# A change to a kernel

A Trainium2 kernel in raw Bass for eight cores. Each change is traced through the code before it is run; then its result is given, and at the end why.

## The inputs

From the reference program:

~~~python
D_MODEL = 1024
BATCH = 8
SEQ = 4096
DEPTH = 2
N_EVEN = (DEPTH + 1) // 2
N_ODD = DEPTH // 2
D_A = D_MODEL // 2
CONV_WIDTH = 31
CONV_PAD = CONV_WIDTH // 2
N_POOL = 4
POOL_WINDOWS = (2, 4, 8, 16)
D_B = D_MODEL // 2
G_POOL = D_B // N_POOL
N_FOURIER = 4
D_C = D_MODEL // 2
H_C = D_C // N_FOURIER
N_SGU = 4
D_D = D_MODEL // 2
H_D = D_D // N_SGU
CHUNK = 128
D_IN_EVEN = 2 * D_A + D_B
D_IN_ODD = D_C + 2 * D_D
D_MIX = D_A + D_B
D_FF = ((8 * D_MODEL // 3 + 255) // 256) * 256
EPS = 1e-6
kernel_name = "hybrid_conv_pool_fourier_sgu_encoder"
def setup_inputs(seed: int = 0) -> dict:
    key = jax.random.key(seed)
    ks = jax.random.split(key, 24)
    f32 = jnp.float32
    nrm = lambda k, shape, scale: jax.random.normal(k, shape, f32) * scale
    return {
        'x': jax.random.normal(ks[0], (BATCH, SEQ, D_MODEL), f32),
        'mix_norm_g': 1.0 + nrm(ks[1], (DEPTH, D_MODEL), 0.02),
        'ffn_norm_g': 1.0 + nrm(ks[2], (DEPTH, D_MODEL), 0.02),
        'ev_w_in': nrm(ks[3], (N_EVEN, D_MODEL, D_IN_EVEN), D_MODEL ** -0.5),
        'ev_conv_w': nrm(ks[4], (N_EVEN, CONV_WIDTH, D_A), CONV_WIDTH ** -0.5),
        'ev_conv_b': nrm(ks[5], (N_EVEN, D_A), 0.02),
        'ev_ln_g': 1.0 + nrm(ks[6], (N_EVEN, D_A), 0.02),
        'ev_ln_b': nrm(ks[7], (N_EVEN, D_A), 0.02),
        'ev_pool_w': nrm(ks[8], (N_EVEN, N_POOL, G_POOL, G_POOL), G_POOL ** -0.5),
        'ev_pool_scale': 1.0 + nrm(ks[9], (N_EVEN, N_POOL, G_POOL), 0.02),
        'ev_w_out': nrm(ks[10], (N_EVEN, D_MIX, D_MODEL), D_MIX ** -0.5),
        'od_w_in': nrm(ks[11], (N_ODD, D_MODEL, D_IN_ODD), D_MODEL ** -0.5),
        'od_fourier_w': nrm(ks[12], (N_ODD, N_FOURIER, H_C, H_C), H_C ** -0.5),
        'od_v_ln_g': 1.0 + nrm(ks[13], (N_ODD, N_SGU, H_D), 0.02),
        'od_v_ln_b': nrm(ks[14], (N_ODD, N_SGU, H_D), 0.02),
        'od_spatial_w': nrm(ks[15], (N_ODD, N_SGU, CHUNK, CHUNK), CHUNK ** -0.5),
        'od_spatial_b': 1.0 + nrm(ks[16], (N_ODD, N_SGU, CHUNK), 0.02),
        'od_w_out': nrm(ks[17], (N_ODD, D_MIX, D_MODEL), D_MIX ** -0.5),
        'ffn_w_gate': nrm(ks[18], (DEPTH, D_MODEL, D_FF), D_MODEL ** -0.5),
        'ffn_w_up': nrm(ks[19], (DEPTH, D_MODEL, D_FF), D_MODEL ** -0.5),
        'ffn_w_down': nrm(ks[20], (DEPTH, D_FF, D_MODEL), D_FF ** -0.5),
        'final_norm_g': 1.0 + nrm(ks[21], (D_MODEL,), 0.02),
    }
~~~

## The kernel

This version passes the check below. Parts that the changes do not touch are left out, as marked.

~~~python
import numpy as np
from contextlib import ExitStack
import concourse.bass as bass
import concourse.mybir as mybir
from concourse.bass_utils import run_bass_kernel_spmd
F32 = mybir.dt.float32
BF16 = mybir.dt.bfloat16
AF = mybir.ActivationFunctionType
ALU = mybir.AluOpType
S = 4096
D = 1024
DFF = 2816
NT = S // 128
NJ = DFF // 128
EPS = 1e-6
NSLOT = 4
class Eng:
    def __init__(self, es, nc, eng, name):
        self.e = eng
        self.name = name
        self.sem = es.enter_context(nc.semaphore("es_" + name))
        self.cnt = 0
        self.seen = {}
    def wait(self, sem, val):
        k = id(sem)
        if self.seen.get(k, 0) >= val:
            return
        self.e.wait_ge(sem, val)
        self.seen[k] = val
    def sig(self, ins):
        self.cnt += 1
        ins.then_inc(self.sem, 1)
        return (self.sem, self.cnt)
class Dep:
    def __init__(self):
        self.w = {}
        self.r = {}
        self.key = None
        self.dead = False
def put(d, ev):
    k = id(ev[0])
    if k not in d or d[k][1] < ev[1]:
        d[k] = ev
class K:
    def __init__(self, es, nc):
# ... lines 46 to 53 left out
        self.ps = es.enter_context(nc.psum_tensor("ps", [128, 8, 512], F32))
        self.psd = [Dep() for _ in range(8)]
# ... lines 56 to 63 left out
    def take(self, key, lo, hi):
        d = Dep()
        d.key = key
        for (l, h, o) in self.spans:
            if l < hi and lo < h:
                o.dead = True
                for ev in list(o.w.values()) + list(o.r.values()):
                    put(d.r, ev)
        self.spans.append((lo, hi, d))
        return d
    def buf(self, name, off, shape, dt, n=None):
        sz = 2 if dt == BF16 else 4
        fs = int(np.prod(shape)) * sz
        self.uid += 1
        assert self.base + off + fs * (n or 1) <= self.end, name
        full = [128] + ([n] if n else []) + list(shape)
        t = self.nc.alloc_sbuf_tensor_at("%s_%d" % (name, self.uid), full, dt, offset=self.base + off,
                                          align_bytes=16)
        deps = []
        old = list(self.spans)
        for i in range(n or 1):
            lo, hi = off + i * fs, off + (i + 1) * fs
            d = Dep()
            d.key = (name, i)
            for (l, h, o) in old:
                if l < hi and lo < h:
                    o.dead = True
                    for ev in list(o.w.values()) + list(o.r.values()):
                        put(d.r, ev)
            self.spans.append((lo, hi, d))
            deps.append(d)
        return t, (deps if n else deps[0])
    def lazy(self, name, off, shape, dt, n, parts=None):
        fs = int(np.prod(shape)) * (2 if dt == BF16 else 4)
        self.uid += 1
        t = self.nc.alloc_sbuf_tensor_at("%s_%d" % (name, self.uid), [128, n] + list(shape), dt,
                                         offset=self.base + off, align_bytes=16)
        return t, Lazy(self, name, off, fs, parts)
    def split(self, d, n):
        out = []
        lo, hi = [(l, h) for (l, h, o) in self.spans if o is d][0]
        for i in range(n):
            x = Dep()
            x.key = d.key + (i,)
            x.r = dict(d.r)
            self.spans.append((lo, hi, x))
            out.append(x)
        return out
    def _pre(self, eng, reads, writes, addw=()):
        assert not any(d.dead for d in list(reads) + list(writes) + list(addw)), "bytes given away"
        for d in reads:
            for ev in d.w.values():
                eng.wait(*ev)
        for d in writes:
            for ev in list(d.w.values()) + list(d.r.values()):
                eng.wait(*ev)
        for d in addw:
            for ev in d.r.values():
                eng.wait(*ev)
    def _post(self, ev, reads, writes, addw=()):
        for d in reads:
            put(d.r, ev)
        for d in writes:
            d.w = {id(ev[0]): ev}
            d.r = {}
        for d in addw:
            put(d.w, ev)
    def op(self, eng, fn, reads=(), writes=(), addw=()):
        self._pre(eng, reads, writes, addw)
        ev = eng.sig(fn(eng.e))
        self._post(ev, reads, writes, addw)
        return ev
    def mm(self, mms, reads=(), writes=(), addw=()):
        self._pre(self.pe, reads, writes, addw)
        extra = []
        ins = None
        for m in mms:
            o, l, r, st, sp = m[:5]
            if len(m) > 5:
                self._pre(self.pe, m[5], ())
                extra += m[5]
            ins = self.nc.tensor.matmul(o, lhsT=l, rhs=r, start=st, stop=sp)
        ev = self.pe.sig(ins)
        self._post(ev, list(reads) + extra, writes, addw)
        return ev
    def dma(self, q, pairs, reads=(), writes=(), addw=(), own=None, transpose=False):
        self._pre(q, reads, writes, addw)
        own = own or (list(writes) + list(addw))[0]
        key = (q.name, own.key)
        if key not in self.dmas:
            self.nsem += 1
            self.dmas[key] = [self.es.enter_context(self.nc.semaphore("ds%d" % self.nsem)), 0]
        s = self.dmas[key]
        for (o, i) in pairs:
            ins = q.e.dma_start(out=o, in_=i, transpose=True) if transpose else q.e.dma_start(out=o, in_=i)
            s[1] += 16
            ins.then_inc(s[0], 16)
        ev = (s[0], s[1])
        self._post(ev, reads, writes, addw)
        return ev
    def banks(self, n=1):
        if n == 2 and self.bank_ptr % 2:
            self.bank_ptr += 1
        b = self.bank_ptr % self.nb
        self.bank_ptr += n
        return b
    def barrier(self):
        evs = [(e.sem, e.cnt) for e in self.engs if e.cnt] + [tuple(s) for s in self.dmas.values()]
        for e in self.engs:
            for ev in evs:
                e.wait(*ev)
class Lazy:
    def __init__(self, k, name, off, fs, parts):
        self.k, self.name, self.off, self.fs, self.parts = k, name, off, fs, parts
        self.d = {}
    def __getitem__(self, i):
        if i not in self.d:
            d = self.k.take((self.name, i), self.off + i * self.fs, self.off + (i + 1) * self.fs)
            self.d[i] = self.k.split(d, self.parts) if self.parts else d
        return self.d[i]
KB = 1024
NAT = 16 * (np.arange(128) % 8) + np.arange(128) // 8
def runs(a, n=512):
    a = np.asarray(a).reshape(128, -1, n)
    return np.ascontiguousarray(a.transpose(1, 0, 2))
def make_consts():
# ... lines 190 to 209 left out
    c["mask"] = np.tile(np.eye(8), (16, 1)).astype(np.float32)
# ... lines 211 to 227 left out
IN_SHAPES = {
# ... lines 229 to 246 left out
def run_pipeline(n, stages, extra=None):
    mx = max(sk for sk, _ in stages)
    for i in range(n + mx):
        for sk, fn in stages:
            t = i - sk
            if 0 <= t < n:
                fn(t)
        if extra is not None:
            extra(i)
def build():
    nc = bass.Bass("TRN2", target_bir_lowering=False)
    T = {n: nc.dram_tensor(n, s, F32, kind="ExternalInput").ap() for n, s in IN_SHAPES.items()}
    out = nc.dram_tensor("out", [NT, 128, D], F32, kind="ExternalOutput").ap()
    xres = nc.dram_tensor("xres", [NT, 128, D], F32, kind="Internal").ap()
    xr1 = nc.dram_tensor("xr1", [NT, 128, D], F32, kind="Internal").ap()
    xnat = nc.dram_tensor("xnat", [NT, 128, D], F32, kind="Internal").ap()
    hdr = nc.dram_tensor("hdr", [NT, 128, D], BF16, kind="Internal").ap()
    pdr = nc.dram_tensor("pdr", [NT, 128, 512], BF16, kind="Internal").ap()
    by_phase = lambda a: a.rearrange("(f t) (q p) d -> f p (t q) d", f=2, p=16)
    cdr = nc.dram_tensor("cdr", [S, 512], BF16, kind="Internal").ap()
    with ExitStack() as es:
        k = K(es, nc)
        pe, act, dve, pool, sp = k.engs
        ps, psd = k.ps, k.psd
        BIG, d_BIG1 = k.buf("BIG", 0, [8, 128], BF16, NT)
        dB = [k.split(d, 2) for d in d_BIG1]
# ... lines 273 to 287 left out
        def rr(key, n):
            i = rrc.get(key, 0)
            rrc[key] = i + 1
            return i % n
        def load_gbc(idx, off, psum):
            t, d = k.buf("gbc", off, [D], F32)
            k.dma(sp, [(t[:], T["norm_g"][idx])], writes=[d])
            if not psum:
                o, wr = t[:], [d]
            else:
                o, wr = ps[:, 6:8, :].rearrange("p b n -> p (b n)"), [psd[6], psd[7]]
            return (o, wr), lambda: k.op(dve, lambda e: e.tensor_scalar(
                out=o, in0=t[:], scalar1=float(np.sqrt(D)), scalar2=None, op0=ALU.mult), reads=[d], writes=wr)
        class Ring:
            def __init__(self, slots):
                self.s = slots
                self.n = 0
            def next(self):
                self.n += 1
                return self.s[(self.n - 1) % len(self.s)]
        def ring(name, off, shape, dt, n):
            t, d = k.buf(name, off, shape, dt, n)
            return Ring([(t[:, i], d[i]) for i in range(n)])
        def rstd(o, i, wide, reads, d):
            m = i.shape[-1]
            ec = epsd[:] if wide else cst_[:, 1, 0:m]
            k.op(pool, lambda e: e.tensor_tensor(out=o, in0=i, in1=ec, op=ALU.add), reads=reads + [d_epsd, d_cst_],
                 writes=[d])
            k.op(pool, lambda e: e.tensor_tensor(out=o, in0=o, in1=cst_[:, 0, 0:m], op=ALU.pow), writes=[d])
        class Norm:
            def __init__(self, gbc, hb):
                self.gbc, self.d_gbc = gbc or (None, None)
                self.hb = hb
                self.st = {}
            def stat(self, t, ap, dep):
                s = rr("ss", 8)
                h, d_h = self.hb.next()
                self.st[t] = [s, ap, dep, h, d_h]
                k.op(act, lambda e: e.activation(out=h, in_=ap, func=AF.Square, accum_out=ssb[:, s, :]),
                     reads=[dep], writes=[d_h, d_ss[s]])
                rstd(ssb[:, s, :], ssb[:, s, :], True, [], d_ss[s])
            def scale(self, t):
                s, ap, dep, h, d_h = self.st[t]
                k.op(dve, lambda e: e.scalar_tensor_tensor(out=h, in0=ap, scalar=ssb[:, s, :],
                                                           in1=self.gbc, op0=ALU.mult, op1=ALU.mult),
                     reads=[dep, d_ss[s]] + self.d_gbc, writes=[d_h])
            def tr(self, t):
                h, d_h = self.st[t][3:]
                k.dma(sp, [(BIG[:, t, :, :], h)], reads=[d_h], writes=dB[t], transpose=True)
            def tr_pe(self, t, ident, d_ident, eng=1):
                h, d_h = self.st[t][3:]
                b = k.banks(2)
                pv = ps[:, b:b + 2, :].rearrange("p b (k q) -> p (b k) q", q=128)
                k.mm([(pv[:, kk, :], h[:, kk * 128:(kk + 1) * 128], ident[:], True, True) for kk in range(8)],
                     reads=[d_h, d_ident], writes=[psd[b], psd[b + 1]])
                evac(eng, BIG[:, t, :, :], pv, [psd[b], psd[b + 1]], dB[t])
            def store(self, t):
                h, d_h = self.st[t][3:]
                k.dma(sp, [(by_phase(hdr)[t // 16, t % 16], h)], reads=[d_h], addw=[d_hdr[t // 16]], own=d_h)
        def dma_runs(q, o, i, **kw):
            return k.dma(q, [(o.rearrange("p (b n) -> p b n", n=512), i.rearrange("b p n -> p b n"))], **kw)
        def h_tr(t):
            k.dma(sp, [(BIG[:, t, :, :], hdr[t])], reads=[d_hdr[t // 16]], writes=dB[t], transpose=True)
        def evac(which, o, i, reads, writes=(), addw=()):
            if which == 0:
                k.op(act, lambda e: e.activation(out=o, in_=i, func=AF.Copy), reads=reads, writes=writes, addw=addw)
            else:
                k.op(dve, lambda e: e.tensor_copy(out=o, in_=i), reads=reads, writes=writes, addw=addw)
        def load_w_in(name, off):
            w, d = k.buf("w_in", off, [8, 512], BF16, 3)
            for i in range(3):
                k.dma(pool, [(w[:, i, :, :], T[name][i].rearrange("k p n -> p k n"))], writes=[d[i]])
            return w, d
        def load_w_out(name, off):
            w, d = k.buf("w_out", off, [D], BF16, 8)
            for i in (4, 6, 0, 2):
                dma_runs(pool, w[:, i:i + 2, :].rearrange("p k n -> p (k n)"),
                         T[name][i:i + 2].rearrange("k b p n -> (k b) p n"), writes=d[i:i + 2])
            return w, d
        class Weights:
            def __init__(self, l, off):
                self.l = l
                self.n = 0
                self.w, self.d = k.buf("wgu", off, [2, 8, 128], BF16, NSLOT)
            def fetch(self, upto):
                while self.n < min(upto, 4 * NJ):
                    s = self.n % NSLOT
                    dma_runs(pool, self.w[:, s].rearrange("p a b c -> p (a b c)"), T["ffn_wgu"][self.l, self.n % NJ],
                             writes=[self.d[s]])
                    self.n += 1
        class OutProj:
            def __init__(self, nrm, wo, d_wo, src, src_dep, dst, dst_dep, xr):
                self.nrm, self.wo, self.d_wo = nrm, wo, d_wo
                self.src, self.src_dep, self.dst, self.dst_dep = src, src_dep, dst, dst_dep
                self.xr = xr
                self.st = {}
            def load(self, t):
                x, d = self.xr.next()
                self.st[t] = [x, d, None]
                k.dma(sp, [(x, self.src(t))], reads=[self.src_dep[t]] if self.src_dep else [], writes=[d])
            def mm(self, t, part=None):
                if self.st[t][2] is None:
                    self.st[t][2] = k.banks(2)
                b = self.st[t][2]
                order = (4, 5, 6, 7, 0, 1, 2, 3)
                sel = order if part is None else order[4 * part:4 * part + 4]
                hs = [0, 1] if part is None else [part]
                for nh in range(2):
                    k.mm([(ps[:, b + nh, :], BIG[:, t, kk, :], self.wo[:, kk, nh * 512:(nh + 1) * 512], kk == 4, kk == 3,
                           [self.d_wo[kk]]) for kk in sel],
                         reads=[dB[t][0 if h else 1] for h in hs],
                         **({"addw": [psd[b + nh]]} if part == 1 else {"writes": [psd[b + nh]]}))
            def add(self, t):
                x, d, b = self.st[t]
                k.op(dve, lambda e: e.tensor_tensor(out=x, in0=x, in1=ps[:, b:b + 2, :].rearrange("p b n -> p (b n)"),
                                                    op=ALU.add), reads=[psd[b], psd[b + 1]], writes=[d])
                k.dma(sp, [(self.dst[t], x)], reads=[d], writes=[self.dst_dep[t]], own=d)
                self.nrm.stat(t, x, d)
        def ffn(l, W, op, nrm, gfin, xr, src, src_dep, bg=None, pre_down3=None, bgd=None, wdt=None, wd_at=None, pro=None):
# ... lines 407 to 410 left out
            for c in range(4):
                st = {}
                def up(j, tg):
                    s = (c * NJ + j) % NSLOT
                    t0 = c * 8 + tg * 4
# ... lines 416 to 427 left out
                def s_load(i):
                    t = c * 8 + i
                    x, d = xr.next()
                    st[i] = [x, d, None]
                    k.dma(sp, [(x, src[t])], reads=[src_dep[t]], writes=[d])
                def s_mm(i):
                    b = k.banks(2)
                    st[i][2] = b
                    for nh in range(2):
                        k.mm([(ps[:, b + nh, :], gT[:, j, i * 128:(i + 1) * 128], wd[:, j, nh * 512:(nh + 1) * 512],
                               j == 0, j == NJ - 1, [d_gT2[j][i // 4], d_wd[j]]) for j in range(NJ)],
                             writes=[psd[b + nh]])
# ... lines 440 to 539 left out
        def x_at(t):
            return (xin2[:, t - 4], d_xin2[t - 4]) if 4 <= t < 8 else (xin[:, t % 4], d_xin[t % 4])
# ... lines 542 to 546 left out
        w_in, d_w1 = k.buf("w_in", 108 * KB, [8, 512], BF16, 3)
        WP, WA, WG = 0, 1, 2
        d_w = [k.split(d, 2) for d in d_w1]
# ... lines 550 to 555 left out
        def n_load(t):
            x, d = x_at(t)
            k.dma(sp, [(x, T["x"][t])], reads=[] if t < 2 else d_w[WP] if t < 6 else [d_w[WA][0]], writes=[d])
        for t in range(1, 8):
            n_load(t)
        b = k.banks(1)
        k.mm([(ps[:, b, :], warm[:, 0:128], warm[:], True, True) for _ in range(26)], reads=[d_warm], writes=[psd[b]])
        hb3, hb2 = ring("hb", 148 * KB, [D], BF16, 3), ring("hb2", 98 * KB, [D], BF16, 2)
        nrm = Norm(gbc0, Ring(hb3.s + hb2.s))
        UTP = 288
# ... lines 566 to 577 left out
        def late_consts(t):
            if t == 5:
                dma_runs(pool, band[:].rearrange("p a b c -> p (a b c)"), T["band"], writes=[d_band])
            if t == 9:
                dma_runs(pool, wsh[:].rearrange("p a b -> p (a b)"), T["ev_conv"], writes=[d_wsh])
            if t == 12:
                k.dma(pool, [(maskf[:], T["mask"])], writes=[d_mask])
                k.dma(pool, [(brow[0:1, :], T["ev_conv_b"])], writes=[d_brow])
                k.dma(pool, [(pwT[:], T["ev_pool_wT"])], writes=[d_pwT])
                k.dma(act, [(evec[:], T["ev_vec"])], writes=[d_evec])
                for v in (0, 272):
                    k.op(pool, lambda e: e.memset(UT[:, :, :, v:v + 16], 0.0), addw=[x for d in d_UT for x in d])
        def n_stat(t):
            nrm.stat(t, *x_at(t))
        def n_tr(t):
            if t < 8:
                nrm.tr_pe(t, ident, d_ident)
            else:
                nrm.tr(t)
        def p_proj(t):
            b = k.banks(1)
            k.mm([(ps[:, b, :], BIG[:, t, kk, :], w_in[:, WP, kk, :], kk == 0, kk == 7) for kk in range(8)],
                 reads=d_w[WP] + dB[t], writes=[psd[b]])
            r = rr("pst", 2)
            evac(0, pst[:, r, :], ps[:, b, :], [psd[b]], [d_pst[r]])
            k.dma(act, [(by_phase(pdr)[t // 16, t % 16], pst[:, r, :])], reads=[d_pst[r]], addw=[d_pdr[t // 16]],
                  own=d_pst[r])
        def ag(t):
            hf, p = divmod(t, 16)
            bl = []
            for w in (WG, WA):
                b = k.banks(1)
                bl.append(b)
                k.mm([(ps[:, b, :], BIG[:, t, kk, :], w_in[:, w, kk, :], kk == 0, kk == 7) for kk in range(8)],
                     reads=d_w[w] + dB[t], writes=[psd[b]])
            s = rr("sg", 2)
            k.op(act, lambda e: e.activation(out=sg[:, s, :], in_=ps[:, bl[0], :], func=AF.Sigmoid),
                 reads=[psd[bl[0]]], writes=[d_sg[s]])
            k.op(dve, lambda e: e.tensor_tensor(out=U[:, hf, :, p, :],
# ... lines 617 to 619 left out
        def ag_half(t, h):
            bl = []
            for w in (WG, WA):
                b = k.banks(1)
                bl.append(b)
                k.mm([(ps[:, b, 0:256], BIG[:, t, kk, :], w_in[:, w, kk, 256 * h:256 * h + 256], kk == 0, kk == 7)
                      for kk in range(8)], reads=[d_w[w][h]] + dB[t], writes=[psd[b]])
            s = rr("sg", 2)
            k.op(act, lambda e: e.activation(out=sg[:, s, 0:256], in_=ps[:, bl[0], 0:256], func=AF.Sigmoid),
                 reads=[psd[bl[0]]], writes=[d_sg[s]])
            k.op(dve, lambda e: e.tensor_tensor(out=U[:, 0, 32 * h:32 * h + 32, t, :],
# ... lines 631 to 633 left out
        def u_tr(hf, i):
            k.dma(sp, [(UT[:, i, :, 16 + 128 * hf:144 + 128 * hf],
                        U[:, hf, 8 * i:8 * i + 8, :, :].rearrange("q g p c -> q (g p c)"))],
                  reads=[d_U[hf]], addw=[d_UT[i][hf]], transpose=True)
        def pool_bank(tg, g):
            b = k.banks(1)
            mms = []
            rd = {}
            for ti in range(4):
                t = tg * 4 + ti
                srcs = []
                if t > 0:
                    srcs.append((t - 1, 3))
                srcs.append((t, 1 if t == 0 else (2 if t == NT - 1 else 0)))
                if t < NT - 1:
                    srcs.append((t + 1, 4))
                for si, (tt, v) in enumerate(srcs):
                    mms.append((ps[:, b, ti * 128:(ti + 1) * 128], p_at(tt)[0][:, g * 128:(g + 1) * 128],
                                band[:, g, v, :], si == 0, si == len(srcs) - 1))
                    rd[tt] = p_at(tt)[1]
            k.mm(mms, reads=[d_band] + list(rd.values()), writes=[psd[b]])
            f = tg // 4
            q0 = (tg % 4) * 32
            evac(g % 2, BIG[:, 16 * f:16 * f + 16, 4 + g, q0:q0 + 32].rearrange("p o (t q) -> p o t q", t=4),
                 ps[:, b, :].rearrange("p (t o q) -> p o t q", t=4, q=8),
                 [psd[b]], addw=[dB[t][1] for t in range(16 * f, 16 * f + 16)])
        pbuf = {}
        def p_at(t):
            return pbuf[t]
        def p_load(lo, hi, off):
            t_, d_ = k.buf("p_sb%d" % lo, off, [512], BF16, hi - lo)
            for t in range(lo, hi):
                pbuf[t] = (t_[:, t - lo], d_[t - lo])
            for t in range(lo, hi, 4):
                n = min(4, hi - t)
                k.dma(sp, [(t_[:, t - lo:t - lo + n], pdr[t:t + n].rearrange("t p d -> p t d"))],
                      reads=[d_pdr[t // 16], d_pdr[(t + n - 1) // 16]], writes=d_[t - lo:t - lo + n])
# ... lines 671 to 678 left out
        def norm_step():
            i = ni[0]
            ni[0] += 1
            if 8 <= i + 2 < NT:
                n_load(i + 2)
            if 0 <= i - 3 < NT:
                n_tr(i - 3)
            if 0 <= i - 1 < NT:
                nrm.scale(i - 1)
            if i < NT:
                n_stat(i)
        for fn, t in jobs:
            if fn == p_proj:
                while ni[0] < min(t + 5 if t < 6 else t + 8, NT + 3):
                    norm_step()
            fn(t)
            if fn == ag:
                late_consts(t)
            if fn == ag and 16 <= t < 24:
                u_tr(0, t - 16)
            if fn == ag and t == 25:
                p_load(0, 15, 132 * KB)
        W0, d_W0 = k.buf("Wc", 96 * KB, [4, 48, 8], BF16)
# ... lines 702 to 709 left out
        def wgen(i):
            w = Wc[i % 2]
            k.op(dve, lambda e: e.tensor_tensor(
                out=w[:].rearrange("p g j c -> p (g j) c"),
                in0=wsh[:, 4 * i:4 * i + 4, :].rearrange("p g j -> p (g j)").unsqueeze(2).to_broadcast([128, 192, 8]),
                in1=maskf[:].unsqueeze(1).to_broadcast([128, 192, 8]), op=ALU.mult),
                reads=[d_wsh, d_mask], writes=[d_Wc[i % 2]])
        def conv(i):
            for blk in range(2):
                b = k.banks(1)
                mms = [(ps[:, b, :], onesr[0:1, :].to_broadcast([1, 128]),
                        brow[0:1, 32 * i:32 * i + 32].rearrange("o (g c) -> o g c", c=8).unsqueeze(2)
                        .to_broadcast([1, 4, 16, 8]), True, False)]
                for gl in range(4):
                    for dq in range(3):
                        c0 = 15 + dq + 128 * blk
                        mms.append((ps[:, b, gl * 128:(gl + 1) * 128], UT[:, i // 2, 4 * (i % 2) + gl, c0:c0 + 128],
                                    Wc[i % 2][:, gl, dq * 16:(dq + 1) * 16, :], False,
                                    gl == 3 and dq == 2))
                k.mm(mms, reads=[d_brow, d_onesr, d_Wc[i % 2], d_UT[i // 2][0], d_UT[i // 2][1]], writes=[psd[b]])
                evac(0, z[blk][:, :, 32 * i:32 * i + 32].rearrange("q o (g c) -> q g o c", c=8),
                     ps[:, b, :].rearrange("q (g o c) -> q g o c", g=4, c=8), [psd[b]], addw=d_z[blk])
# ... lines 732 to 735 left out
        def ln_stat(n):
            t0, t1 = groups[n]
            r = n % 2
            for t in range(t0, t1):
                k.op(dve, lambda e: e.bn_stats(out=bst[:, 0, t - t0, :], in_=z[t // 16][:, t % 16, :]),
                     reads=[d_z[t // 16][t % 16]], addw=[d_bst[0]])
            for i in range(t1 - t0):
                k.op(dve, lambda e: e.bn_aggr(out=mv[:, r, i, :], in_=bst[:, 0, i, :]), reads=[d_bst[0]],
                     addw=[d_mv[r]])
            m = t1 - t0
            rstd(rs[:, r, 0, 0:m], mv[:, r, 0:m, 1], False, [d_mv[r]], d_rs[r])
        def ln_norm(n):
# ... lines 748 to 753 left out
            for t in range(t0, t1):
                if t < 16:
                    v, d_v = vn.next()
                else:
                    v, d_v = vn_at(t)
                k.op(act, lambda e: e.activation(out=v, in_=z[t // 16][:, t % 16, :], func=AF.Identity,
                                                 scale=rs[:, r, 0, t - t0:t - t0 + 1],
                                                 bias=rs[:, r, 1, t - t0:t - t0 + 1]),
# ... lines 762 to 764 left out
        def vn_at(t):
            return (BIG[:, t + 1, 0:4, :].rearrange("p c q -> p (c q)"), dB[t + 1][0]) if t < NT - 1 else vn31
        def vn_tr(t):
            v, d_v = vn_at(t)
            k.dma(sp, [(BIG[:, t, 0:4, :], v)], reads=[d_v], writes=[dB[t][0]], transpose=True)
        lnv = {}
        LN_PE = 8
        def ln_silu(n):
            t0, t1 = groups[n]
            if n < LN_PE:
                b = k.banks(2)
                for t in range(t0, t1):
                    v, d_v = lnv[t]
                    k.mm([(ps[:, b + t - t0, c * 128:(c + 1) * 128], v[:, c * 128:(c + 1) * 128], ident[:], True, True)
                          for c in range(4)], reads=[d_v, d_ident], writes=[psd[b + t - t0]])
                for c in range(4):
                    k.op(act, lambda e: e.activation(out=BIG[:, t0:t1, c, :], in_=ps[:, b:b + 2, c * 128:(c + 1) * 128],
                                                     func=AF.Silu, scale=evec[:, 0, c:c + 1], bias=evec[:, 1, c:c + 1]),
                         reads=[d_evec, psd[b], psd[b + 1]], addw=[dB[t][0] for t in range(t0, t1)])
                return
            for c in range(4):
                k.op(act, lambda e: e.activation(out=BIG[:, t0:t1, c, :], in_=BIG[:, t0:t1, c, :], func=AF.Silu,
                                                 scale=evec[:, 0, c:c + 1], bias=evec[:, 1, c:c + 1]),
                     reads=[d_evec], writes=[dB[t][0] for t in range(t0, t1)])
        def wfold(g):
            b = k.banks(2)
            for nh in range(2):
                k.mm([(ps[:, b + nh, :], pwT[:, g, :], wo[:, 4 + g, nh * 512:(nh + 1) * 512], True, True)],
                     reads=[d_pwT, d_wo[4 + g]], writes=[psd[b + nh]])
            for nh in range(2):
                evac(nh, wo[:, 4 + g, nh * 512:(nh + 1) * 512], ps[:, b + nh, :], [psd[b + nh]],
                     **({"writes": [d_wo[4 + g]]} if nh == 0 else {"addw": [d_wo[4 + g]]}))
        wgen(0)
        wgen(1)
        for tg in range(8):
            for g in range(4):
                pool_bank(tg, g)
        z0, d_z0 = k.buf("z0", 64 * KB, [512], F32, 16)
        z1, d_z1 = k.buf("z1", 120 * KB, [512], F32, 16)
# ... lines 804 to 830 left out
        def prologue(op, npre, loaded, feed):
# ... lines 832 to 837 left out
            for t in range(npre):
                op.mm(t, 0)
            feed(-1)
            def scale(t):
                op.nrm.scale(t)
                if t + len(op.xr.s) < 8:
                    op.load(t + len(op.xr.s))
                if t < 3:
                    op.nrm.tr(t)
            for i in range(7):
                op.mm(i, 1 if i < npre else None)
                if i >= 5:
                    op.nrm.tr_pe(i - 2, ident, d_ident, 0)
# ... lines 851 to 854 left out
            def pro(j, after):
# ... lines 856 to 861 left out
                if j == 0:
                    op.mm(7)
                    op.add(7)
                if j == 2:
# ... lines 866 to 894 left out
        k.nb = 8
        k.op(act, lambda e: e.activation(out=silw[:, 0:2], in_=silw[:, 0:2], func=AF.Silu), writes=[d_silw])
        pro = prologue(op, 2, 2, feed0)
        hbr = ring("hb", 196 * KB, [D], BF16, 2)
# ... lines 899 to 901 left out
        def pre1():
            w1["w"], w1["d"] = load_w_in("od_w_in", 160 * KB)
        def bg0(c, j):
            if c == 2 and 3 <= j < 19:
                h_tr(j - 3)
            if c:
                return
# ... lines 909 to 925 left out
        def bgd0(c, i):
            if c == 0:
                for t in range(16 + 3 * (i - 1), min(19 + 3 * (i - 1), NT)):
                    if t >= 16:
                        vn_tr(t)
                if i >= 5 and i % 2 == 1 and i < 9:
                    ln_silu(8 + (i - 5) // 2)
                if i >= 9:
                    ln_silu(8 + i - 7)
        ffn(0, Wf, op, nrm2, None, xr, xres, d_xres, bg0, pre1, bgd=bgd0, wd_at=wd_at, pro=pro)
        w_in, d_w = w1["w"], w1["d"]
        k.nb = 8
        cst, d_cst = k.buf("cst", 144 * KB, [512], BF16, 4)
        d_cdr = Dep()
        ctm, d_ctm = k.buf("ctm", 64 * KB, [32, 512], BF16)
        gcs, d_gcs = k.buf("gcs", 96 * KB, [2, 32, 128], BF16)
        m3, d_m3 = k.buf("m3", 112 * KB, [4, 6, 128], BF16)
        vln, d_vln = k.buf("vln", 118 * KB, [512], F32)
        o = 122 * KB
        swT, d_swT = k.buf("swT", o, [4, 128], BF16)
        fw, d_fw = k.buf("fw", o + 1024, [4, 128], BF16)
        cs128, d_cs = k.buf("cs128", o + 2048, [2, 128], BF16)
        f32m, d_f32 = k.buf("f32m", o + 2560, [128], BF16)
        sbrow, d_sbrow = k.buf("sbrow", o + 2816, [512], BF16)
        blT, d_blT = k.buf("blT", o + 3840, [128], BF16)
        sel8, d_sel8 = k.buf("sel8", o + 4096, [512], BF16)
        sb8, d_sb8 = k.buf("sb8", o + 5120, [512], BF16)
        onesc, d_onesc = k.buf("onesc", o - 2048, [8], BF16)
        vt, d_vt = k.buf("vt", 128 * KB, [512], F32, 8)
        uT, d_uT = k.buf("uT", 184 * KB, [4, 512], BF16, 3)
        d_uT4 = [k.split(d, 4) for d in d_uT]
        vn, d_vn = k.buf("vn", 196 * KB, [512], BF16, 6)
        bst, d_bst = k.buf("bst", sm, [4, 6], F32, 4)
        mv, d_mv = k.buf("mv", sm + 384, [4, 4, 2], F32, 2)
        rs, d_rs = k.buf("rs", sm + 640, [2, 4, 4], F32, 2)
        d_rs4 = [k.split(d, 4) for d in d_rs]
        k.op(dve, lambda e: e.memset(onesc[:], 1.0), writes=[d_onesc])
        def od_consts(i):
            if i == 10:
                k.dma(pool, [(cs128[:], T["cs128"])], writes=[d_cs])
                k.dma(pool, [(fw[:], T["od_fourier_w"])], writes=[d_fw])
                k.dma(pool, [(f32m[:], T["f32m"])], writes=[d_f32])
            if i == 13:
                k.dma(pool, [(swT[:], T["od_spatial_wT"])], writes=[d_swT])
                k.dma(pool, [(sel8[0:8, :], T["sel8"])], writes=[d_sel8])
                k.dma(pool, [(sb8[0:8, :], T["od_spatial_b"])], writes=[d_sb8])
                k.dma(pool, [(blT[0:8, :], T["od_vln_b"])], writes=[d_blT])
                k.dma(act, [(vln[:], T["od_vln"])], writes=[d_vln])
        def c_proj(t):
            b = k.banks(1)
            k.mm([(ps[:, b, :], BIG[:, t, kk, :], w_in[:, 0, kk, :], kk == 0, kk == 7) for kk in range(8)],
                 reads=[d_w[0]] + dB[t], writes=[psd[b]])
            evac(0, cst[:, t % 4, :], ps[:, b, :], [psd[b]], [d_cst[t % 4]])
            k.dma(act, [(cdr[t * 128:(t + 1) * 128, :], cst[:, t % 4, :])], reads=[d_cst[t % 4]], addw=[d_cdr],
                  own=d_cst[t % 4])
        for t in range(16):
            c_proj(t)
            h_tr(16 + t)
            od_consts(t)
        sc = 1.0 / np.sqrt(4096.0 * 128.0)
        def od_setup():
            for h in range(4):
                b = k.banks(1)
                k.mm([(ps[:, b, 0:128], cs128[:, 0, :], fw[:, h, :], True, True),
                      (ps[:, b, 128:256], cs128[:, 1, :], fw[:, h, :], True, True)],
                     reads=[d_cs, d_fw], writes=[psd[b]])
                for sl, src_, sgn in ((0, 0, 1), (1, 1, -1), (2, 1, 1), (3, 0, 1), (4, 1, -1), (5, 0, -1)):
                    k.op(act, lambda e: e.activation(out=m3[:, h, sl, :], in_=ps[:, b, src_ * 128:(src_ + 1) * 128],
                                                     func=AF.Copy, scale=float(sgn * sc)),
                         reads=[psd[b]], addw=[d_m3])
            b = k.banks(1)
            k.mm([(ps[0:8, b, :], onesc[:], swT[:], True, True)], reads=[d_onesc, d_swT], writes=[psd[b]])
            k.op(dve, lambda e: e.tensor_tensor(out=sbrow[0:8, :], in0=ps[0:8, b, :], in1=sel8[0:8, :], op=ALU.mult),
                 reads=[psd[b], d_sel8], writes=[d_sbrow])
            k.op(dve, lambda e: e.tensor_tensor(out=sbrow[0:8, :], in0=sbrow[0:8, :], in1=sb8[0:8, :], op=ALU.add),
                 reads=[d_sb8], writes=[d_sbrow])
        def u_proj(tg):
            r = tg % 3
            for c in range(4):
                b = k.banks(1)
                k.mm([(ps[:, b, :], w_in[:, 1, kk, c * 128:(c + 1) * 128], BIG[:, 4 * tg:4 * tg + 4, kk, :], kk == 0,
                       kk == 7) for kk in range(8)],
                     reads=[d_w[1]] + [x for t in range(4 * tg, 4 * tg + 4) for x in dB[t]], writes=[psd[b]])
                k.op(act, lambda e: e.activation(out=uT[:, r, c, :], in_=ps[:, b, :], func=AF.Gelu),
                     reads=[psd[b]], writes=[d_uT4[r][c]])
        def v_proj(t):
            b = k.banks(1)
            k.mm([(ps[:, b, :], BIG[:, t, kk, :], w_in[:, 2, kk, :], kk == 0, kk == 7) for kk in range(8)],
                 reads=[d_w[2]] + dB[t], writes=[psd[b]])
            k.op(act, lambda e: e.activation(out=vt[:, t % 8, :], in_=ps[:, b, :], func=AF.Gelu),
                 reads=[psd[b]], writes=[d_vt[t % 8]])
        def v_stat(t):
            tg, ti = divmod(t, 4)
            r = tg % 2
            for h in range(4):
                k.op(dve, lambda e: e.bn_stats(out=bst[:, ti, h, :], in_=vt[:, t % 8, h * 128:(h + 1) * 128]),
                     reads=[d_vt[t % 8]], addw=[d_bst[ti]])
            for h in range(4):
                k.op(dve, lambda e: e.bn_aggr(out=mv[:, r, ti, h, :], in_=bst[:, ti, h, :]),
                     reads=[d_bst[ti]], addw=[d_mv[r]])
        def v_rs1(t):
            tg, ti = divmod(t, 4)
            r = tg % 2
            rstd(rs[:, r, 0, ti], mv[:, r, ti, :, 1], False, [d_mv[r]], d_rs4[r][ti])
        def v_norm(t):
            tg, ti = divmod(t, 4)
            r = tg % 2
            for h in range(4):
                k.op(dve, lambda e: e.tensor_scalar(out=vt[:, t % 8, h * 128:(h + 1) * 128],
                                                    in0=vt[:, t % 8, h * 128:(h + 1) * 128],
                                                    scalar1=mv[:, r, ti, h, 0:1], scalar2=rs[:, r, 0, ti, h:h + 1],
                                                    op0=ALU.subtract, op1=ALU.mult),
                     reads=[d_vt[t % 8], d_mv[r], d_rs4[r][ti]], writes=[d_vt[t % 8]])
            k.op(pool, lambda e: e.tensor_tensor(out=vn[:, t % 6, :], in0=vt[:, t % 8, :], in1=vln[:],
                                                 op=ALU.mult), reads=[d_vt[t % 8], d_vln], writes=[d_vn[t % 6]])
        def sv(t):
            tg, ti = divmod(t, 4)
            r = tg % 3
            b = k.banks(1)
            mms = [(ps[:, b, :], blT[0:8, :], sbrow[0:8, :], True, False)]
            for h in range(4):
                mms.append((ps[:, b, h * 128:(h + 1) * 128], vn[:, t % 6, h * 128:(h + 1) * 128], swT[:, h, :], False,
                            h == 3))
            k.mm(mms, reads=[d_vn[t % 6], d_swT, d_sbrow, d_blT], writes=[psd[b]])
            k.op(dve, lambda e: e.tensor_tensor(out=BIG[:, t, 4:8, :], in0=ps[:, b, :].rearrange("p (h q) -> p h q", h=4),
                                                in1=uT[:, r, :, ti * 128:(ti + 1) * 128], op=ALU.mult),
                 reads=[psd[b]] + d_uT4[r], writes=[dB[t][1]])
        nev = [0]
        fev = [(0, 0)]
        def ev2(o, i, reads, writes=(), addw=()):
            nev[0] += 1
            evac(fev[0][nev[0] % 2], o, i, reads, writes, addw)
        def f_s1(h, gs=range(0, 32, 4)):
            for g0 in gs:
                b = k.banks(1)
                k.mm([(ps[:, b, i * 128:(i + 1) * 128],
                       ctm[:, g0 + i, h * 128:(h + 1) * 128],
                       f32m[:], True, True) for i in range(4)],
                     reads=[d_ctm, d_f32], writes=[psd[b]])
                ev2(A[:, :, g0 * 4:(g0 + 4) * 4].rearrange("p r (i j) -> p i r j", i=4),
                    ps[:, b, :].rearrange("p (i r j) -> p i r j", i=4, j=4), [psd[b]], [d_A[g0 // 4]])
        def f_mix(h, bs=range(0, 32, 2)):
            for b0 in bs:
                b = k.banks(1)
                mms = []
                for i in range(2):
                    f = b0 + i
                    o = ps[:, b, i * 256:(i + 1) * 256]
                    fr = f if f <= 16 else 32 - f
                    one = f in (0, 16)
                    mms.append((o, A[:, fr, :], m3[:, h, 0:2, :], True, one))
                    if not one:
                        mms.append((o, A[:, 16 + fr, :], m3[:, h, 2:4, :] if f < 16 else m3[:, h, 4:6, :], False, True))
                k.mm(mms, reads=d_A + [d_m3], writes=[psd[b]])
                ev2(Y[:, b0 // 2], ps[:, b, :].rearrange("p (b d) -> p b d", b=2), [psd[b]], [d_Y[b0 // 2]])
        def f_gcs(h):
            for b0 in range(0, 32, 4):
                b = k.banks(1)
                mms = []
                for i in range(4):
                    y = Y[:, (b0 + i) // 2, i % 2, :]
                    mms.append((ps[:, b, i * 128:(i + 1) * 128], y[:, 0:128], gcs[:, 0, b0 + i, :], True, False))
                    mms.append((ps[:, b, i * 128:(i + 1) * 128], y[:, 128:256], gcs[:, 1, b0 + i, :], False, True))
                k.mm(mms, reads=[d_Y[b0 // 2], d_Y[b0 // 2 + 1], d_gcs], writes=[psd[b]])
                ov = BIG[:, :, h, :].rearrange("d t (a b) -> d t a b", b=32)[:, :, :, b0:b0 + 4]
                ev2(ov, ps[:, b, :].rearrange("d (b t a) -> d t a b", b=4, a=4), [psd[b]],
                    addw=[dB[t][0] for t in range(NT)])
        def f_first(n):
            if n < 4:
                f_s1(0, range(8 * n, 8 * n + 8, 4))
            else:
                f_mix(0, range(8 * (n - 4), 8 * (n - 4) + 8, 2))
        def f_gcs_part(h, b0):
            b = k.banks(1)
            mms = []
            for i in range(4):
                y = Y[:, (b0 + i) // 2, i % 2, :]
                mms.append((ps[:, b, i * 128:(i + 1) * 128], y[:, 0:128], gcs[:, 0, b0 + i, :], True, False))
                mms.append((ps[:, b, i * 128:(i + 1) * 128], y[:, 128:256], gcs[:, 1, b0 + i, :], False, True))
            k.mm(mms, reads=[d_Y[b0 // 2], d_Y[b0 // 2 + 1], d_gcs], writes=[psd[b]])
            ov = BIG[:, :, h, :].rearrange("d t (a b) -> d t a b", b=32)[:, :, :, b0:b0 + 4]
            ev2(ov, ps[:, b, :].rearrange("d (b t a) -> d t a b", b=4, a=4), [psd[b]],
                addw=[dB[t][0] for t in range(NT)])
        for i in range(NT):
            if i == 4:
                od_setup()
            if i == 8:
                for t in range(16, NT):
                    c_proj(t)
                k.dma(sp, [(ctm[:].rearrange("p g c -> p (g c)"), cdr.rearrange("(p g) c -> p (g c)", g=32))],
                      reads=[d_cdr], writes=[d_ctm])
                A, d_A1 = k.buf("A", 160 * KB, [32, 128], BF16)
                d_A = k.split(d_A1, 8)
                Y, d_Y = k.buf("Y", 144 * KB, [2, 256], BF16, 16)
            if i in (12, 14):
                dma_runs(pool, gcs[:, (i - 12) // 2].rearrange("p a b -> p (a b)"), T["gcs"][(i - 12) // 2],
                         **{"writes" if i == 12 else "addw": [d_gcs]})
            if i % 4 == 0:
                u_proj(i // 4)
            v_proj(i)
            if i >= 5:
                sv(i - 5)
            if i >= 14 and i % 2 == 0 and i < 30:
                f_first((i - 14) // 2)
            if i >= 1:
                v_stat(i - 1)
                v_rs1(i - 1)
            if i >= 3:
                v_norm(i - 3)
        v_stat(NT - 1)
        v_rs1(NT - 1)
        v_norm(NT - 3)
        v_norm(NT - 2)
        for n in range(8):
            f_gcs_part(0, 4 * n)
            if n in (0, 2, 4):
                sv(NT - 5 + n // 2)
            if n == 0:
                v_norm(NT - 1)
        sv(NT - 2)
        fev[0] = (0, 1)
        f_s1(1)
        sv(NT - 1)
        wo, d_wo = load_w_out("od_w_out", 168 * KB)
        gbc3, gscale3 = load_gbc(3, 202 * KB, True)
        f_mix(1)
        k.nb = 6
        for h in range(1, 4):
            if h < 3:
                f_s1(h + 1)
            f_gcs(h)
            if h < 3:
                f_mix(h + 1)
            if h == 1:
                gscale3()
                wdt = k.lazy("wd", 108 * KB, [D], BF16, NJ)
                for j in range(10, 18):
                    dma_runs(pool, wdt[0][:, j, :], T["ffn_wd"][1, j], writes=[wdt[1][j]])
            if h == 2:
                xpt, d_xpt = k.buf("xp", 72 * KB, [D], F32, 4)
                for i in range(4):
                    k.dma(sp, [(xpt[:, i], xnat[i])], reads=[d_xnat[0]], writes=[d_xpt[i]])
        Wf = Weights(1, 152 * KB)
        xr3, d_xr3 = k.buf("xr", 184 * KB, [D], F32, 3)
        slots = [(xr3[:, i], d_xr3[i]) for i in range(3)]
        xr = Ring(slots)
        xpro = Ring([(xpt[:, i], d_xpt[i]) for i in range(4)] + slots)
        hbp = ring("hbp", 88 * KB, [D], BF16, 4)
        op = OutProj(Norm(gbc3, hbp), wo, d_wo, lambda t: xnat[t], [d_xnat[t // 16] for t in range(NT)], xr1, d_xr1,
                     xpro)
        def feed1(i):
            if i in (0, 3):
                Wf.fetch(2 + 2 * (i // 3))
            if i == 99:
                op.nrm.hb = hbr
        pro = prologue(op, 0, 4, feed1)
        hbr = ring("hb", 196 * KB, [D], BF16, 2)
        gfin, gsf = load_gbc(4, 200 * KB, False)
        def bg1(c, j):
            if c == 0 and j == 14:
                gsf()
        ffn(1, Wf, op, None, gfin, xr, xr1, d_xr1, bg1, wdt=wdt,
# ... lines 1188 to 1190 left out
def _rep(v, n=128):
    return np.ascontiguousarray(np.broadcast_to(np.asarray(v, np.float32).reshape(1, -1), (n, v.size)))
# ... lines 1193 to 1197 left out
    def win(w, order):
        v = f(w)[0].reshape(8, 128, 3, 512)[:, :, order]
        return np.ascontiguousarray(v.transpose(2, 0, 1, 3))
# ... lines 1201 to 1230 left out
_NC_CACHE = {}
# ... lines 1232 to 1246 left out
~~~

## The check

Each version is built for the chip and then run in the instruction-level simulator with its race detector on. The run must end, and the outputs must be finite and agree with the reference within bounds. A version can fail by a data race, a semaphore race, a deadlock, NaN or inf, wrong values, a read of memory that it has not written, or a refusal by the build. The simulator fills memory that was never written with NaN and refuses most reads of bytes that still belong to an earlier tile.

## Change 1, to the kernel above

~~~diff
--- before.py
+++ after.py
@@ -978,10 +978,6 @@
             evac(0, cst[:, t % 4, :], ps[:, b, :], [psd[b]], [d_cst[t % 4]])
             k.dma(act, [(cdr[t * 128:(t + 1) * 128, :], cst[:, t % 4, :])], reads=[d_cst[t % 4]], addw=[d_cdr],
                   own=d_cst[t % 4])
-        for t in range(16):
-            c_proj(t)
-            h_tr(16 + t)
-            od_consts(t)
         sc = 1.0 / np.sqrt(4096.0 * 128.0)
         def od_setup():
             for h in range(4):
@@ -999,15 +995,14 @@
                  reads=[psd[b], d_sel8], writes=[d_sbrow])
             k.op(dve, lambda e: e.tensor_tensor(out=sbrow[0:8, :], in0=sbrow[0:8, :], in1=sb8[0:8, :], op=ALU.add),
                  reads=[d_sb8], writes=[d_sbrow])
-        def u_proj(tg):
+        def u_quarter(tg, c):
             r = tg % 3
-            for c in range(4):
-                b = k.banks(1)
-                k.mm([(ps[:, b, :], w_in[:, 1, kk, c * 128:(c + 1) * 128], BIG[:, 4 * tg:4 * tg + 4, kk, :], kk == 0,
-                       kk == 7) for kk in range(8)],
-                     reads=[d_w[1]] + [x for t in range(4 * tg, 4 * tg + 4) for x in dB[t]], writes=[psd[b]])
-                k.op(act, lambda e: e.activation(out=uT[:, r, c, :], in_=ps[:, b, :], func=AF.Gelu),
-                     reads=[psd[b]], writes=[d_uT4[r][c]])
+            b = k.banks(1)
+            k.mm([(ps[:, b, :], w_in[:, 1, kk, c * 128:(c + 1) * 128], BIG[:, 4 * tg:4 * tg + 4, kk, :], kk == 0,
+                   kk == 7) for kk in range(8)],
+                 reads=[d_w[1]] + [x for t in range(4 * tg, 4 * tg + 4) for x in dB[t]], writes=[psd[b]])
+            k.op(act, lambda e: e.activation(out=uT[:, r, c, :], in_=ps[:, b, :], func=AF.Gelu),
+                 reads=[psd[b]], writes=[d_uT4[r][c]])
         def v_proj(t):
             b = k.banks(1)
             k.mm([(ps[:, b, :], BIG[:, t, kk, :], w_in[:, 2, kk, :], kk == 0, kk == 7) for kk in range(8)],
@@ -1106,27 +1101,38 @@
             ov = BIG[:, :, h, :].rearrange("d t (a b) -> d t a b", b=32)[:, :, :, b0:b0 + 4]
             ev2(ov, ps[:, b, :].rearrange("d (b t a) -> d t a b", b=4, a=4), [psd[b]],
                 addw=[dB[t][0] for t in range(NT)])
+        sv_next = [0]
+        def sv_upto(n):
+            while sv_next[0] < n:
+                sv(sv_next[0])
+                sv_next[0] += 1
+        for i in range(8):
+            c_proj(i)
+            h_tr(16 + i)
+            od_consts(i + 8)
         for i in range(NT):
-            if i == 4:
+            if i == 3:
                 od_setup()
-            if i == 8:
-                for t in range(16, NT):
-                    c_proj(t)
+            if i < 8:
+                c_proj(8 + i)
+                h_tr(24 + i)
+            elif i < 16:
+                c_proj(2 * i)
+                c_proj(2 * i + 1)
+            if i == 15:
                 k.dma(sp, [(ctm[:].rearrange("p g c -> p (g c)"), cdr.rearrange("(p g) c -> p (g c)", g=32))],
                       reads=[d_cdr], writes=[d_ctm])
                 A, d_A1 = k.buf("A", 160 * KB, [32, 128], BF16)
                 d_A = k.split(d_A1, 8)
                 Y, d_Y = k.buf("Y", 144 * KB, [2, 256], BF16, 16)
-            if i in (12, 14):
-                dma_runs(pool, gcs[:, (i - 12) // 2].rearrange("p a b -> p (a b)"), T["gcs"][(i - 12) // 2],
-                         **{"writes" if i == 12 else "addw": [d_gcs]})
-            if i % 4 == 0:
-                u_proj(i // 4)
+            if i in (16, 18):
+                dma_runs(pool, gcs[:, (i - 16) // 2].rearrange("p a b -> p (a b)"), T["gcs"][(i - 16) // 2],
+                         **{"writes" if i == 16 else "addw": [d_gcs]})
+            u_quarter(i // 4, i % 4)
             v_proj(i)
-            if i >= 5:
-                sv(i - 5)
-            if i >= 14 and i % 2 == 0 and i < 30:
-                f_first((i - 14) // 2)
+            sv_upto(i - 4)
+            if i >= 20 and i % 2 == 0:
+                f_first((i - 20) // 2)
             if i >= 1:
                 v_stat(i - 1)
                 v_rs1(i - 1)
@@ -1134,18 +1140,20 @@
                 v_norm(i - 3)
         v_stat(NT - 1)
         v_rs1(NT - 1)
+        f_first(6)
         v_norm(NT - 3)
+        sv_upto(NT - 4)
+        f_first(7)
         v_norm(NT - 2)
+        v_norm(NT - 1)
+        sv_upto(NT - 3)
         for n in range(8):
             f_gcs_part(0, 4 * n)
-            if n in (0, 2, 4):
-                sv(NT - 5 + n // 2)
-            if n == 0:
-                v_norm(NT - 1)
-        sv(NT - 2)
+            if n in (1, 4):
+                sv_upto(sv_next[0] + 1)
         fev[0] = (0, 1)
         f_s1(1)
-        sv(NT - 1)
+        sv_upto(NT)
         wo, d_wo = load_w_out("od_w_out", 168 * KB)
         gbc3, gscale3 = load_gbc(3, 202 * KB, True)
         f_mix(1)
~~~

### Trace

1. Hunks in diff order.
   - The loop `c_proj(t); h_tr(16 + t); od_consts(t)` for t 0..15 is removed (buffers cst, cdr, BIG 16..31, the constants).
   - `u_proj(tg)` becomes `u_quarter(tg, c)`: one bank and one uT[r, c] per call.
   - A counter `sv_next` with `sv_upto(n)` is added. A new loop over i 0..7 calls `c_proj(i)`, `h_tr(16 + i)`, `od_consts(i + 8)`.
   - In the main loop `od_setup` moves from i=4 to 3. `c_proj` is spread over i 0..15, and the rest of `h_tr` over i 0..7.
   - The ctm load and the A and Y allocations move from i=8 to 15. The gcs loads move from i=12, 14 to 16, 18.
   - `f_first` starts at i=20 instead of 14, and calls 6 and 7 fall after the loop.
   - The tail reorders `v_norm` and `sv` around `f_gcs_part(0, ·)`.

2. Coverage of `c_proj` and `h_tr`. The first loop gives c_proj 0..7 and h_tr 16..23. Main trips 0..7 give `c_proj(8 + i)` = 8..15 and `h_tr(24 + i)` = 24..31. Trips 8..15 give 2i and 2i+1: 16, 17 at i=8; 22, 23 at i=11; 30, 31 at i=15. All 32 tiles are projected once. c_proj(16) at i=8 follows h_tr(16) from the first loop, and c_proj(24) at i=12 follows h_tr(24) at i=0. Its reads `dB[t]` make the PE wait for the transpose's full count. BIG 0..15 comes from `h_tr(j - 3)` in `bg0`, j 3..18, as before.

3. Constants. `od_consts(i + 8)` takes 8..15, so branch 10 runs at i=2 and branch 13 at i=5. Every destination buffer is allocated above. `od_setup` at i=3 reads d_cs, d_fw, d_swT, d_sel8 and d_sb8, all written by DMAs emitted in the first loop. Is m3 or sbrow used too early? The first sv is at i=5 and the first f_mix at i=28. Order closes through d_sbrow and d_m3.

4. Can A or Y be allocated while their bytes are needed? w_in starts at 160 KB with 8 KB per slice, so slice 0 is 160..168. `A` is 32·128·2 = 8 KB at 160..168 and kills d_w[0], whose only reader is `c_proj`. At i=15 the `elif i < 16` branch emits c_proj(30) and c_proj(31) before `if i == 15`, so no later `_pre` meets a dead d_w[0]. Slice 1 begins at 168, and the strict `l < hi` test leaves it alive for `u_quarter`. Y is 16·1 KB at 144..160 and kills cst (144..148), again used only by c_proj. `buf` copies the old writers and readers into `d.r`, and `split` copies them on, so the first A evacuation waits for the PE readers of the weights, and Y for the cst stores.

5. Does the ctm load see all of cdr? c_proj stores with `addw=[d_cdr], own=d_cst[t % 4]`: four semaphores, eight stores each, final count 128. A slot's next evacuation writes d_cst and so waits for the previous store; no two stores share a semaphore in flight. `put` keeps the highest count for each, and the SP load waits for all four at 128. The Trainium skill says that only the full DMA count means the data landed, and each wait here is such a multiple. Closed by `reads=[d_cdr]`.

6. gcs halves. At i=16, `(i - 16) // 2` is 0 with "writes"; at i=18 it is 1 with "addw". d_gcs ends at count 32 on one semaphore, and the first wait seeing it comes in `f_gcs_part` after both, at 32. No reader takes the intermediate 16.

7. uT with quarters. The old call wrote all four c at i=4tg; quarter c now runs at i=4tg+c. Does sv(4tg) read a quarter not yet written? `sv_upto(i - 4)` at trip i emits sv(i-5), so sv(4tg) is emitted at 4tg+5, after c=3 at 4tg+3. For tg=0: quarters at 0..3, sv(0) at 5. Its reads cover all `d_uT4[r]`. Reuse: tg=3 takes slot 0 at i=12..15, while sv(3), the last reader of tg=0, is emitted at i=8. For tg=7 the quarters run at 28..31, before sv(28) in the tail; they reuse slot 1, last read by sv(19) at i=24.

8. BIG overwrites. sv(t) replaces channels 4:8 of tile t at trip t+5. Late quarters of that group are the suspicion: tile 4tg is still needed at i=4tg+3, before 4tg+5. v_proj(t) is at t. c_proj(16) is at 8, against sv(16) at 21; c_proj(31) at 15. `writes=[dB[t][1]]` makes DVE wait for those readers. `f_gcs_part` writes channel 0 after the loop, when every projection has been emitted, and its addw waits for the readers in dB[t][0].

9. vn, six slots, and vt, eight slots. v_norm(t) at trip t+3 overwrites t-6, whose sv is emitted at t-1. v_proj(t) overwrites vt of t-8, last read by v_norm(t-8) at trip t-5. Loop end: i=31 gives sv(26) and v_norm(28). Tail: v_norm(29) takes slot 5 (old 23), sv(27), v_norm(30) slot 0 (old 24), v_norm(31) slot 1 (old 25), sv(28). Then n=1 gives sv(29), n=4 gives sv(30), and `sv_upto(NT)` gives sv(31). Every sv runs once, after its v_norm.

10. `f_first`. Trips 20, 22, 24, 26 run n=0..3, filling A groups 0..7 by g0 = 0, 4, ..., 28. Trips 28 and 30 run n=4, 5 (b0 0..6, 8..14); the tail runs n=6, 7 (b0 16..22, 24..30). Y slots 0..15 are complete before `f_gcs_part(0, 0)`. f_mix reads d_A and m3; A is complete at n=3. `f_s1(1)` rewrites A after all f_mix(0), with a wait on its readers.

11. Statistics. v_stat, v_rs1 and v_norm keep their distances (i-1, i-1, i-3); only v_norm(31) moves ahead of `f_gcs_part(0, 0)`. Its mv[1] and rs inputs come from v_stat(31) and v_rs1(31), already emitted. No later v_stat touches mv.

12. PSUM. Every bank that the changed calls use is taken by `k.banks` and guarded by psd between engines. The call counts are unchanged (32 c, 5 setup, 32 u, 32 v, 32 sv, the same Fourier calls), so bank_ptr at `k.nb = 6` is what it was. u_quarter's matmul starts with kk == 0 and covers the full bank, hence the accumulation flags clear it properly.

13. Later allocations. `load_w_out` at 168..184 KB kills w_in slices 1 and 2 after the last quarter and v_proj. gbc3 at 202 KB starts where vn ends (196 + 6). wdt 10..17 lands at 128..144 over vt, dead only after every v_norm. No dead token is used again in the printed lines.

14. Deadlock or a transpose clash? Every wait names an event emitted earlier, so in-order queues cannot cycle. All h_tr transposes stay on SP, a single stream; the Trainium skill warns of corruption only between two transposing streams. `u_proj` has no remaining caller in the printed lines; the lines left out of ffn, prologue and __init__ are not altered by this diff.

15. Weighing: no fault was found. The riskiest access is A over w_in slice 0 at i=15, closed because c_proj(31) is emitted in the branch just above and `buf` carries its readers into A's token. Next comes the split uT group, closed by the two-trip distance from quarter 3 to sv. The forecast is a pass.

Verdict before the run: it passes the check (chance of passing: 94 in 100).

### Result

The version passed the check. It also gave the right result on a Trainium2 chip.

## Why change 1 passed

A near version read memory that it had not written, or went out of bounds:

~~~text
RuntimeError: Attempt to read data for sbuf tensor vln_53_12761 (id: 58) accessed memory that's potentially conflicting with
  - wd_44_3919 (line 99, 
~~~

From that version to this one:

~~~diff
--- before.py
+++ after.py
@@ -1110,6 +1110,7 @@
             c_proj(i)
             h_tr(16 + i)
+            od_consts(i + 8)
         for i in range(NT):
-            if i == 14:
+            if i == 3:
                 od_setup()
             if i < 8:
@@ -1119,5 +1120,4 @@
                 c_proj(2 * i)
                 c_proj(2 * i + 1)
-            od_consts(i)
             if i == 15:
                 k.dma(sp, [(ctm[:].rearrange("p g c -> p (g c)"), cdr.rearrange("(p g) c -> p (g c)", g=32))],
~~~

The easiest place to break was the order of the odd-layer constants against their first readers. `v_norm(i - 3)` starts at i=3, and its Pool multiply reads `vln[:]`. `sv(0)`, at i=5, reads `swT`, `blT` and `sbrow`. Here `od_consts(i + 8)` runs in the short loop before the main loop, so branch 10 comes at its i=2 and branch 13 at its i=5. The `vln` DMA is therefore emitted before the first `v_norm`, and `reads=[d_vt[t % 8], d_vln]` makes Pool wait for it. `od_setup` at i=3 then follows its inputs and precedes `sv(0)`.

The near version called `od_consts(i)` inside the main loop, so the `vln` load came at i=13. `v_norm(0)` to `v_norm(9)` were emitted at i=3 to 12, when d_vln had no write event to wait for. The message names `vln` and the earlier tile `wd`; by the code, the likely reader is `v_norm(0)`. Its `od_setup` at i=14 also came after `sv(0)` to `sv(8)`, a further fault that its message does not show.

The deciding rule comes from the code and the message: `_pre` waits only for events already recorded, and most reads of bytes still held by an earlier tile are refused. The kernel before the change was protected by `od_consts(t)` in a separate loop before the main one.

The trace in hindsight. The forecast was right. Step 3 decided it: branches 10 and 13 of `od_consts(i + 8)` run at i=2 and i=5 of the first loop, ahead of `od_setup` and the first `sv`. It asked only about m3 and sbrow, though; the likely reader at fault in the near version, `v_norm(0)` on `vln` at i=3, was never set against its load. Step 15 ranked A over w_in slice 0 as riskiest instead. The counts in steps 5, 7, 9 and 10 recount correctly. The result bears out, for this schedule, the overlays of steps 4 and 13 and the uT, vn and vt reuse; the separate chip run gave the right result. No verdict rested on a left-out line.

To carry over. When setup loads are moved into or out of a pipelined loop, compare the trip that emits each load with the first trip of every reader, since `_pre` can wait only for a write already recorded.
